# A change to a kernel

A Trainium2 kernel in raw Bass. Each change is traced through the code before it is run; then its result is given, and at the end why.

## The inputs

From the reference program:

~~~python
D_MODEL = 1024
BATCH = 1
SEQ = 256
DEPTH = 2
N_NSA_HEADS = 8
N_NSA_KV = 2
NSA_GROUP = N_NSA_HEADS // N_NSA_KV
N_SB_HEADS = 4
N_FOX_HEADS = 4
HEAD_DIM = D_MODEL // (N_NSA_HEADS + N_SB_HEADS + N_FOX_HEADS)
MIX_WIDTH = (N_NSA_HEADS + N_SB_HEADS + N_FOX_HEADS) * HEAD_DIM
ROPE_DIM = HEAD_DIM // 4
ROPE_THETA = 500000.0
CMP_BLOCK = 32
CMP_STRIDE = 16
CMP_HIDDEN = HEAD_DIM
SEL_BLOCK = 64
SEL_TOPK = 16
WINDOW = 512
Q_BLOCK = 128
SEL_Q_BLOCK = 32
MEM_LEN = 256
N_MEM_HEADS = 4
MEM_HEAD_DIM = 64
D_FF = 2816
CONV_WIDTH = 3
EPS = 1e-6
NSA_Q = N_NSA_HEADS * HEAD_DIM
NSA_KV = N_NSA_KV * HEAD_DIM
NSA_GATES = 3 * N_NSA_HEADS
SB_W = N_SB_HEADS * HEAD_DIM
FOX_W = N_FOX_HEADS * HEAD_DIM
IN_COLS = NSA_Q + 6 * NSA_KV + NSA_GATES + 3 * SB_W + 3 * FOX_W + N_FOX_HEADS
GRID_W = 64
CTX_LEN = 256
N_MIXERS = 2
RET_HEADS = 4
RET_QK_DIM = D_MODEL // RET_HEADS
RET_V_DIM = 2 * D_MODEL // RET_HEADS
RET_CHUNK = 128
DECAY_EXP_FWD = 5.0
DECAY_EXP_BWD = 5.5
def setup_inputs(seed=0):
    out = dict(first_inputs(seed))
    for name, value in second_inputs(seed + 1).items():
        if name != "x":
            out[name + "_2"] = value
    return out
def setup_inputs(seed=0):
    import zlib
    import numpy as np
    out = dict(_drawn_inputs(seed))
    spreads = {}
    factors = {'norm_mix': 3.144,
     'b_forget': 3.522,
     'cmp_pe_k': 8.0,
     'norm_cross': 8.0,
     'norm_mem': 8.0,
     'conv_b': 4.748,
     'norm_mix_2': 3.9,
     'norm_ffn_2': 6.535,
     'final_norm_2': 2.715}
    for name, (base, spread) in spreads.items():
        noise = np.random.default_rng([zlib.crc32(name.encode()), seed]).standard_normal(out[name].shape)
        drawn = base * np.exp(spread * noise) if base else spread * noise
        out[name] = __import__('jax').numpy.asarray(drawn.astype(out[name].dtype))
    for name, factor in factors.items():
        out[name] = (out[name] * factor).astype(out[name].dtype)
    return out
~~~

## The kernel

This version passes the check below. Parts that the changes do not touch are left out, as marked.

~~~python
import numpy as np
from contextlib import ExitStack
import concourse.bass as bass
from concourse import mybir
S = 256
D = 1024
KB = D // 128
DEPTH = 2
DH = 64
D_FF = 2816
FB = D_FF // 128
NC_BLK = 16
N_CMP = 15
CMP_L = 32
IN_COLS = 2844
EPS = 1e-6
NEG = -1e30
PIECE = 1024
RING = 8
LAG = 5
RET_HEADS = 4
FIRST = ["qkv", "mk", "out", "mq", "mv", "mo", "up", "down"]
ORDER = [8, 15, 9, 10, 0, 1, 2, 3, 16, 17, 4, 5, 11, 12, 18, 19, 6, 7, 13, 14, 20, 21]
MIX = len(ORDER) // 2
STAGES = [("qkv", 0, 2 * MIX, 0), ("mk", 0, 2, 0), ("out", 0, 8, 1), ("mq", 0, 2, 0), ("mv", 0, 2, 0), ("mo", 0, 2, 0),
# ... lines 26 to 32 stand in the diff
N_MOD = 48
def stage_table():
    table, r, p, j = [], 0, 0, 0
    for name, i, n, ada in STAGES:
        steps = n // 2
        with_ada = steps - 1 if name in INTO_X else steps
        table.append(dict(name=name, layer=i, n=n, ada=ada, steps=steps, r0=r, base=r + 2, p0=p, per=2 + ada, j0=j,
                          last_ada=ada if name not in INTO_X else 0))
# ... lines 41 to 45 left out
TABLE, N_STREAM = stage_table()
def next_piece(st, i, s):
    return i * st["per"] + (st["base"] + s * (st["per"] // 2))
def piece_place(st, i, s):
    if type(i) is int and i == 0:
        return st["r0"] + s
    return i * st["per"] + (st["base"] - st["per"] + s * (st["per"] // 2))
# ... lines 53 to 58 left out
V_MIX = _take(2 * KB)
# ... lines 60 to 66 left out
V_ADAB = _take(2 * 48)
# ... lines 68 to 71 left out
V_FINAL1 = _take(KB)
NV = _v[0]
# ... lines 74 to 76 left out
C_ID = _take(128)
# ... lines 78 to 120 left out
    for half, pos in enumerate((t // 64, t % 64)):
# ... lines 122 to 131 left out
        own = np.where(i >= j, np.exp(np.maximum(i - j, 0) * lf), 0) + np.where(j >= i, np.exp(np.maximum(j - i, 0) * lb), 0)
# ... lines 133 to 135 left out
class Chain:
    def __init__(self, eng, sem):
        self.eng, self.sem, self.n, self.i, self.per = eng, sem, 0, None, 0
    def value(self):
        return self.n if self.i is None else self.i * self.per + self.n
    def link(self, ins):
        ins.then_inc(self.sem, 1)
        self.n += 1
        self.eng.wait_ge(self.sem, self.value())
# ... lines 145 to 149 left out
def transformer(nc, xT_d, memT_d, ctxT_d, cond_d, stream_d, vecs_d, const_d, rope1_d, rope2_d, decay_d,
# ... lines 151 to 154 left out
    with ctx:
        def sb(name, shape, dt=F32):
            return ctx.enter_context(nc.sbuf_tensor(name, shape, dt))
        def sem(name):
            return ctx.enter_context(nc.semaphore(name))
        ring = sb("ring", [128, RING, PIECE])
        WH = sb("WH", [128, 2, PIECE], F32R)
# ... lines 162 to 169 stand in the diff
        rms = sb("rms", [128, S])
        rstd1 = sb("rstd", [128, S + 2])
        rstd = rstd1[:, 0:S]
        rstd_m = sb("rstd_m", [128, S])
        vecs = sb("vecs", [128, NV])
# ... lines 175 to 180 stand in the diff
        gwg = sb("gwg", [128, KB, 32])
        gates = sb("gates", [128, 2, 24])
# ... lines 183 to 203 left out
        modc = sb("modc", [128, 2 * KB])
        gs = sb("gs", [128, 6, KB])
# ... lines 206 to 208 left out
        def at(name, shape, kb, dt=F32):
            return nc.alloc_sbuf_tensor_at(name, shape, dt, offset=arena_at + kb * 1024)
# ... lines 211 to 233 left out
        Q2 = at("Q2", [128, 8, S], 0)
        G2 = at("G2", [128, 16, S], 8)
# ... lines 236 to 245 stand in the diff
        CU = at("CU", [128, KB, S + 2], 48)
        CV = at("CV", [128, KB, S], 58)
        ybuf = at("ybuf", [128, KB, S], 48)
        og = ybuf
        accs = ctx.enter_context(nc.psum_tensor("accs", [128, 4, 512], F32))
        projs = ctx.enter_context(nc.psum_tensor("projs", [128, 2, 512], F32))
        acc = [accs[:, i, :] for i in range(4)]
        proj = [projs[:, i, :] for i in range(2)]
        ob = [ctx.enter_context(nc.psum_tensor(f"ob{i}", [128, 512], F32)) for i in range(2)]
        misc = ob[1]
        ident = const[:, C_ID:C_ID + 128]
# ... lines 257 to 259 left out
        in_x, in_x2, in_mem, in_vec, in_ones, in_const, in_ctx = (
# ... lines 261 to 263 left out
        in_decay = [sem("in_decay0"), sem("in_decay1")]
        arrived = [sem(f"arrived{r}") for r in range(RING)]
        loaded = sem("loaded")
        consumed = sem("consumed")
        wh_ready = sem("wh_ready")
        mm_done = sem("mm_done")
        bank_free = [sem("bank_free0"), sem("bank_free1")]
        sq_ready, sq_used, rms_ready = sem("sq_ready"), sem("sq_used"), sem("rms_ready")
        t_ready, nh_ready, nl_ready = sem("t_ready"), sem("nh_ready"), sem("nl_ready")
# ... lines 273 to 278 left out
        swap_used, cos_done, rope_done = sem("swap_used"), sem("cos_done"), sem("rope_done")
# ... lines 280 to 289 left out
        tap_ready, silu_ready, prod_ready, fh_ready, fl2_ready = (
            sem(n) for n in ("tap_ready", "silu_ready", "prod_ready", "fh_ready", "fl2_ready"))
        in_cond, mod_ready, ret_sc, ret_w, ret_o, ret_g, ret_sq, ret_ms, ret_rms, ret_t, ret_h, ret_l = (
            sem(n) for n in ("in_cond", "mod_ready", "ret_sc", "ret_w", "ret_o", "ret_g", "ret_sq", "ret_ms", "ret_rms", "ret_t", "ret_h", "ret_l"))
# ... lines 294 to 299 stand in the diff
        vm_ready = sem("vm_ready")
        ret_q, ret_qs = sem("ret_q"), sem("ret_qs")
        ret_wh, ret_wl, ret_vh = sem("ret_wh"), sem("ret_wl"), sem("ret_vh")
# ... lines 303 to 335 left out
        def loop(eng, steps, step, chain=None, per=0, peel=0):
# ... lines 337 to 384 left out
        def _(act):
# ... lines 386 to 449 left out
            def square(src, m, kb):
                if kb >= 4:
                    act.wait_ge(sq_used, 8 * m + kb - 3)
                A(scr1[:, kb % 4, :], src[:, kb, :], ACT.Square).then_inc(sq_ready, 1)
            def squares(blocks):
                def go():
                    act.preload_act_table(ACT.Sqrt)
                    for kb in range(KB):
                        x_is(n["x"] + kb // blocks + 1)
                        square(x, n["norm"], kb)
                return go
            def root():
                act.wait_ge(sq_used, 8 * n["norm"] + 8)
                A(rms[:], misc[:, 0:S], ACT.Sqrt, bias=eps, scale=1.0 / D).then_inc(rms_ready, 1)
                n["norm"] += 1
# ... lines 465 to 475 left out
            def side_sums():
                act.wait_ge(sq_used, 8 * n["norm"] + 8)
                A(rms[:], misc[:, 0:S], ACT.Copy).then_inc(sum_ready, 1)
                n["norm"] += 1
            def raw_root():
                act.wait_ge(ms_done, n["raw"] + 1)
                A(rms[:], misc[:, S:2 * S], ACT.Sqrt, bias=eps, scale=1.0 / (32 * D)).then_inc(rms_ready, 1)
                n["raw"] += 1
# ... lines 484 to 495 left out
            def high(m, kb, shift=None, sel=0):
                act.wait_ge(t_ready, 8 * m + kb + 1)
                A(AH[:, kb, sel, :], scr2[:, kb % 4, :], ACT.Identity,
                  bias=0.0 if shift is None else shift[:, kb:kb + 1]).then_inc(nh_ready, 1)
# ... lines 500 to 572 left out
            for i in range(DEPTH):
# ... lines 574 to 602 left out
                def aside(step):
# ... lines 604 to 617 left out
                    if step == 4 and i == 0:
# ... lines 619 to 624 stand in the diff
                        act.wait_ge(gate_sum, i + 1)
                        A(gates[:], ob[0][:, 0:56].rearrange("p (t c) -> p t c", t=2)[:, :, 0:24], ACT.Sigmoid).then_inc(gates_ready, 1)
                        act.wait_ge(part_mm, 2 * i + 2)
                        A(csum[:], accs[:, 0:2, 0:DH], ACT.Copy).then_inc(part_ready, 1)
# ... lines 629 to 721 left out
                def last_rows(step, s):
                    if is_first(step) and s == 0:
                        up_silu(FB - 1)
                        upper(FB - 1, n["pair"] + FB)
# ... lines 726 to 732 stand in the diff
            K = DEPTH * len(FIRST)
            def second_ffn(k, layer):
                def swiglu(step, s):
                    if s == 0:
                        if is_first(step):
                            act.preload_act_table(ACT.Silu)
                        act.wait_ge(bank_free[0], step + (n["q"] + 2))
# ... lines 740 to 760 left out
            A(rms[:], prod[:], ACT.Sqrt, bias=eps, scale=1.0 / D).then_inc(rms_ready, 1)
            n["norm"] += 1
            act.wait_ge(mod_ready, 1)
            for kb in range(KB):
                high(n["scaled"], kb, shift=mod_of(0, 0))
# ... lines 766 to 811 stand in the diff
                act.wait_ge(ret_ms, h + 1)
                A(rms[:], proj[0][:, S:2 * S], ACT.Sqrt, bias=eps, scale=1.0 / (32 * 512)).then_inc(ret_rms, 1)
            def ret_quarters(h):
                act.wait_ge(ret_q, h + 1)
                A(rms[:], proj[0][:, 0:S], ACT.Copy).then_inc(ret_qs, 1)
# ... lines 817 to 844 stand in the diff
                    ret_root(RET_HEADS - 1)
                if step == 1:
                    ret_high(RET_HEADS - 1)
# ... lines 848 to 867 left out
        def _(dve):
# ... lines 869 to 990 left out
            def root(dst=None):
                dve.wait_ge(rms_ready, n["norm"] + 1)
                chain.link(V.reciprocal((dst or rstd)[:], rms[:]))
                n["norm"] += 1
            def scaled(m, src, gain, kb, by):
                if kb >= 4:
                    dve.wait_ge(nl_ready, 8 * m + kb - 3)
                V.scalar_tensor_tensor(out=scr2[:, kb % 4, :], in0=src[:, kb, :], scalar=gain[:, kb:kb + 1], in1=by[:],
                                       op0=ALU.mult, op1=ALU.mult).then_inc(t_ready, 1)
# ... lines 1000 to 1094 left out
            for i in range(DEPTH):
# ... lines 1096 to 1116 left out
                def sine(part, nb):
                    dve.wait_ge(in_swap[part % 2], 32 * (2 * i + part // 2 + 1))
                    V.tensor_tensor(cv[:, 0:nb, :], swapped[part % 2][:, 0:nb, :],
                                    rope1[:, 1, :].unsqueeze(1).to_broadcast([128, nb, S]), ALU.mult).then_inc(swap_used, 1)
                    dve.wait_ge(swap_used, 4 * i + part + 1)
                def turned_by(part, b0, nb):
                    dve.wait_ge(cos_done, 4 * i + part + 1)
                    V.tensor_tensor(P[:, b0:b0 + nb, :], P[:, b0:b0 + nb, :], cv[:, 0:nb, :], ALU.add).then_inc(rope_done, 1)
                    dve.wait_ge(rope_done, 4 * i + part + 1)
# ... lines 1126 to 1217 left out
                def taken(step):
                    dve.wait_ge(mm_done, TABLE[k0 + 6]["p0"] + 2 * step + 2)
                    V.tensor_tensor(us[:], (accs[:, 2:4, 0:S] if step % 2 else projs[:, :, 0:S]),
                                    rstd.unsqueeze(1).to_broadcast([128, 2, S]), ALU.mult).then_inc(taken_ready, 1)
                def up_taps(step):
                    cw = V_CW + i * 2 * FB * 3
                    dve.wait_ge(tap_ready, n["tap"] + step + 1)
                    chain.link(V.tensor_tensor(cv[:, :, 1:S], cv[:, :, 1:S], taps[:, :, 0:S - 1], ALU.add))
                    for s in range(2):
# ... lines 1227 to 1237 stand in the diff
                    for step in range(FB):
                        split(next_piece(st, step, 0) if step + 1 < FB else TABLE[k0 + 7]["r0"], st["p0"] + 2 * step + 2, 0)
                        if step and step + 1 < FB:
                            product(step - 1)
                        elif step:
                            dve.wait_ge(conv_ready, n["conv"] + 2 * step)
# ... lines 1244 to 1246 left out
                        split(next_piece(st, step, 1) if step + 1 < FB else TABLE[k0 + 7]["r0"] + 1, st["p0"] + 2 * step + 3, 1)
                        up_taps(step)
                up_stage(TABLE[k0 + 6])
# ... lines 1250 to 1267 stand in the diff
                          [(2, mod_of(1, 1), V_MIX2 + KB), (3, mod_of(1, 4), V_FFN2 + KB)]][part]
                for c, scale, gain in scales:
# ... lines 1270 to 1277 stand in the diff
            V.tensor_tensor(prod[:], ob[0][:, 0:S], rstd_m[:], ALU.mult).then_inc(both_ready, 1)
            root(rstd_m)
            chain.link(V.tensor_tensor(rstd_m[:], rstd_m[:], rstd[:], ALU.mult))
# ... lines 1281 to 1306 left out
            def sine(rot):
                dve.wait_ge(in_swap[rot % 2], 32 * 2 * DEPTH + 32 * (rot // 2 + 1))
                V.tensor_tensor(cv[:], swapped[rot % 2][:], rope2[:, 2 * S:4 * S].rearrange("p (a n) -> p a n", a=2), ALU.mult).then_inc(swap_used, 1)
                dve.wait_ge(swap_used, 4 * DEPTH + rot + 1)
            def turned_by(rot):
                what, h = (Q2, K2)[rot // 4], rot % 4
# ... lines 1313 to 1354 stand in the diff
                V.tensor_tensor(W2L, scr1, W2H[:, h, :, :].bitcast(F32), ALU.subtract).then_inc(ret_wl, 1)
            def gated(h):
# ... lines 1357 to 1361 left out
            def normed(h):
                dve.wait_ge(ret_rms, h + 1)
                chain.link(V.reciprocal(rstd[:], rms[:]))
                g4 = G2[:, 4 * h:4 * h + 4, :]
                V.tensor_tensor(g4, g4, rstd[:].unsqueeze(1).to_broadcast([128, 4, S]), ALU.mult).then_inc(ret_t, 1)
            def ret_low(h):
# ... lines 1368 to 1400 stand in the diff
                    normed(RET_HEADS - 1)
                if step == 2:
                    ret_low(RET_HEADS - 1)
# ... lines 1404 to 1511 left out
        def _(pe):
            T = nc.tensor
            n = dict(norm=0, split=0, raw=0, q=0, u=0, soft=0, o=0, bank=0)
            def mm(out, lhsT, rhs, start, stop):
                return T.matmul(out, lhsT, rhs, start=start, stop=stop, skip_group_check=True)
            def turn_over(count, bank=ob[0]):
                for _ in range(count):
                    mm(bank[:], still[:, 0:128], still[:], True, True)
# ... lines 1520 to 1532 left out
            def summed(half, squares=None):
                pe.wait_ge(sq_ready, 8 * n["norm"] + 4 * half + 4)
                for c in range(4):
                    mm(misc[32 * c:32 * c + 32, 0:S], ones[:, 0:32], scr[:, 4 * half + c, :] if squares is None else squares[:, c, :],
                       half == 0, half == 1).then_inc(sq_used, 1)
            def total():
                pe.wait_ge(sum_ready, n["raw"] + 1)
                mm(misc[:, S:2 * S], ones, rms[:], True, True).then_inc(ms_done, 1)
                n["raw"] += 1
            def make(k, hi, lo, w=S, fresh=False, after=None, raw=False, taken=None):
# ... lines 1543 to 1646 left out
                else:
                    if alone == 3:
                        step(1, (acc[2], acc[3]))
                        step(2, ago=1)
                    if st["steps"] > alone:
# ... lines 1652 to 1658 stand in the diff
                def step(i, first, amid=None):
                    for s in range(2):
                        pe.wait_ge(wh_ready, i * 2 + (st["p0"] + s + 1))
# ... lines 1662 to 1672 left out
                def last_step(i, first):
                    for s in range(2):
# ... lines 1675 to 1684 left out
                        if s == 0:
                            pe.wait_ge(consumed, piece_place(st, i, s) + 1)
                            for t in range(8):
                                ins = mm(half(t), lower(s, t), hi(i, s), False, False)
                            ins.then_inc(mm_done, 1)
                    pe.wait_ge(bank_done, n["bank"] + 4)
                    pe.sem_inc(mm_done, 1)
# ... lines 1692 to 1697 stand in the diff
                        after_first()
                    first = 1
                    if until:
# ... lines 1701 to 1703 left out
                        first = until[0]
                        until[1]()
                    if first < st["steps"] - 1:
# ... lines 1707 to 1717 stand in the diff
                both = (0, 64)
# ... lines 1719 to 1818 left out
            for i in range(DEPTH):
# ... lines 1820 to 1947 left out
                pe.wait_ge(bank_free[0], n["q"] + 1)
                pe.wait_ge(bank_free[1], n["q"] + 1)
                attend(units_memory(), between=memory_values)
# ... lines 1951 to 1957 stand in the diff
                add_gated(k + 1, gated - FB, FB)
            for bank in (misc, ob[0]):
# ... lines 1960 to 2010 stand in the diff
                ins.then_inc(ret_q, 1)
# ... lines 2012 to 2049 stand in the diff
            G0 = FB * DEPTH
            second_ffn(K + 5, G0 + FB)
            make(K + 7, XS(AHs), XS(ALs), S + 2, raw=True)
# ... lines 2053 to 2057 left out
    kb, nb = w.shape[0] // 128, w.shape[1] // 128
# ... lines 2059 to 2065 left out
def layout(inp):
    a = {k: np.asarray(v) for k, v in inp.items()}
    heads = np.arange(8).reshape(2, 4).T.reshape(-1)
# ... lines 2069 to 2079 left out
        blocks = np.concatenate([w[:, :512][:, perm_q]] + [w[:, c] for c in (qs, qf)] + [w[:, c][:, two] for c in (kc, ks, kw)]
                                + [w[:, c] for c in (ksb, kf, vc, vs, vw, vsb, vf)], 1)
# ... lines 2082 to 2105 left out
    for at, (name, i, n, per_step) in enumerate(STAGES):
        assert len(pieces[name, i]) == n, (name, len(pieces[name, i]), n)
        st, w = TABLE[at], pieces[name, i]
        stream[st["r0"]], stream[st["r0"] + 1] = w[0], w[1]
        for step in range(st["steps"]):
# ... lines 2111 to 2116 left out
    for at, name in ((V_MIX, "norm_mix"), (V_CROSS, "norm_cross"), (V_MEM, "norm_mem"), (V_FFN, "norm_ffn"),
                     (V_CW, "conv_w"), (V_CB, "conv_b"), (V_ADAB, "ada_b_2"),
                     (V_MIX2, "norm_mix_2"), (V_FFN2, "norm_ffn_2"), (V_CW2, "conv_w_2")):
# ... lines 2120 to 2129 left out
    f0 = IN_COLS - 4
# ... lines 2131 to 2135 left out
    return dict(xT=features_first(a["x"][0]), memT=features_first(a["mem"][0]), ctxT=features_first(a["ctx_2"][0]),
                cond=np.ascontiguousarray(np.stack([a["c_2"][0], a["c_ctx_2"]])), stream=stream, vecs=v, const=constants(), rope1=rope_first(), rope2=rope_second(), decay=decays().reshape(RET_HEADS, 128, 4 * S),
                gw=np.ascontiguousarray(gw), w1=np.ascontiguousarray(w1), w2=np.ascontiguousarray(w2))
# ... lines 2139 to 2149 left out
~~~

## The check

Each version is built for the chip and then run in the instruction-level simulator with its race detector on. The run must end, and the outputs must be finite and agree with the reference within bounds. A version can fail by a data race, a semaphore race, a deadlock, NaN or inf, wrong values, a read of memory that it has not written, or a refusal by the build. The simulator fills memory that was never written with NaN and refuses most reads of bytes that still belong to an earlier tile.

## Change 1, to the kernel above

~~~diff
--- before.py
+++ after.py
@@ -26,7 +26,7 @@
           ("up", 0, 2 * FB, 0), ("down", 0, FB, 1),
           ("qkv", 1, 2 * MIX, 0), ("mk", 1, 2, 0), ("out", 1, 8, 1), ("mq", 1, 2, 0), ("mv", 1, 2, 0), ("mo", 1, 2, 0),
           ("up", 1, 2 * FB, 0), ("down", 1, FB, 2),
-          ("rq", 0, 8, 0), ("rg", 0, 16, 0), ("rk", 0, 8, 2), ("rv", 0, 16, 2), ("ro", 0, 16, 2),
+          ("rq", 0, 8, 0), ("rk", 0, 8, 2), ("rg", 0, 16, 0), ("rv", 0, 16, 2), ("ro", 0, 16, 2),
           ("f13", 0, 2 * FB, 1), ("f2", 0, FB, 0),
           ("cx", 1, 16, 0), ("cb", 1, 8, 0), ("co", 1, 8, 0), ("f13", 1, 2 * FB, 0), ("f2", 1, FB, 0)]
 INTO_X = ("out", "mo", "down", "ro", "f2", "co")
@@ -162,8 +162,8 @@
         WL = sb("WL", [128, 2, PIECE], F32R)
         WX = sb("WX", [128, PIECE], F32R)
         x = sb("x", [128, KB, S])
-        AHs = sb("AH", [128, KB, 2, S + 2], F32R)
-        ALs = sb("AL", [128, KB, 2, S + 2], F32R)
+        both = sb("rows", [128, 2 * KB, 2, S + 2], F32R)
+        AHs, ALs = both[:, 0:KB, :, :], both[:, KB:2 * KB, :, :]
         AH, AL = AHs[:, :, :, 0:S], ALs[:, :, :, 0:S]
         scr = sb("scr", [128, 8, S])
         scr1, scr2 = scr[:, 0:4, :], scr[:, 4:8, :]
@@ -175,6 +175,7 @@
         const = sb("const", [128, NCONST])
         still = sb("still", [128, 512], BF16)
         identb = sb("identb", [128, 128], BF16)
+        identr = sb("identr", [128, 128], F32R)
         mqkb = sb("mqkb", [128, 128], BF16)
         mkqb = sb("mkqb", [128, 128], BF16)
         gw = sb("gw", [128, KB, 32])
@@ -236,10 +237,11 @@
         K2 = at("K2", [128, 8, 2 * S], 24)
         W2H = at("W2H", [128, RET_HEADS, 4, S], 24, F32R)
         W2L = WX[:].rearrange("p (a n) -> p a n", a=4)
-        V2H = at("V2H", [128, 4, 512], 40, F32R)
-        V2L = at("V2L", [128, 4, 512], 48, F32R)
+        tokH = at("tokH", [128, 4, D], 40, F32R)
+        tokL = at("tokL", [128, 4, D], 56, F32R)
+        TH, TL = AH[:, :, 0, :], AL[:, :, 0, :]
         GL = at("GL", [128, 16, S], 8, F32R)
-        GH = at("GH", [128, 16, S], 56, F32R)
+        GH = both[:, :, 1, 0:S]
         D2 = at("D2", [128, 2, 4 * S], 72)
         rope2 = at("rope2", [128, 4 * S], 56)
         ctxT = at("ctxT", [128, KB, S], 48)
@@ -294,6 +296,7 @@
         y_ready, out_done, ret_v = sem("y_ready"), sem("out_done"), sem("ret_v")
         both_ready = sem("both_ready")
         taken_ready = sem("taken_ready")
+        tok_mm, tok_high, tok_low, ret_sum = (sem(n) for n in ("tok_mm", "tok_high", "tok_low", "ret_sum"))
         sum_ready, ms_done, gl_ready, gate_sum, conv_ready = (
             sem(n) for n in ("sum_ready", "ms_done", "gl_ready", "gate_sum", "conv_ready"))
         bank_done = sem("bank_done")
@@ -619,6 +622,7 @@
                         raw_root()
                         act.wait_ge(in_const, 16)
                         A(identb[:], ident, ACT.Copy)
+                        A(identr[:], ident, ACT.Copy)
                         A(mqkb[:], const[:, C_MQK:C_MQK + 128], ACT.Copy)
                         A(mkqb[:], const[:, C_MKQ:C_MKQ + 128], ACT.Copy)
                     if step == 5:
@@ -726,7 +730,23 @@
                 if i == 0:
                     raw_norm(k0 + 7, vecs[:, V_MIX + KB:V_MIX + 2 * KB], 0, 2, evac=last_rows)
                 else:
-                    weights(k0 + 7, last_rows, peel=1, banks=False, tail=squares(2))
+                    def context(step):
+                        if step in (0, 1):
+                            act.wait_ge(in_ctx, 16)
+                            for kb in range(4 * step, 4 * step + 4):
+                                A(scr[:, kb, :], ctxT[:, kb, :], ACT.Square).then_inc(sq_ready, 1)
+                        if step == 3:
+                            side_sums()
+                        if step == 5:
+                            act.preload_act_table(ACT.Sqrt)
+                            raw_root()
+                        if step in (7, 9):
+                            act.wait_ge(mod_ready, 1)
+                            for kb in range(2 * step - 14, 2 * step - 10):
+                                high(n["scaled"], kb, shift=modc[:, 0:8], sel=1)
+                    weights(k0 + 7, last_rows, banks=False, tail=squares(2), after=context)
+                    n["split"] += 1
+                    n["scaled"] += 1
                     n["x"] += 4
                 n["pair"] += FB
                 n["conv"] += 2 * FB
@@ -766,46 +786,48 @@
             n["split"] += 1
             n["scaled"] += 1
             n["x"] += 8
-            def swap(rot, steps):
+            before_rot = n["q"]
+            def swap(rot):
                 what, h = (Q2, K2)[rot // 4], rot % 4
                 for s in range(2):
-                    act.wait_ge(bank_free[s], n["q"] + steps + 1)
+                    act.wait_ge(bank_free[s], before_rot + rot + 2)
                 act.wait_ge(swap_used, 4 * DEPTH + rot - 1)
                 for dst, src in ((0, 64), (64, 0)):
                     act.dma_start(swapped[rot % 2][dst:dst + 64, :, :], what[src:src + 64, 2 * h:2 * h + 2, 0:S]).then_inc(in_swap[rot % 2], 16)
-            def context(step):
-                if step in (0, 1):
-                    act.wait_ge(in_ctx, 16)
-                    for kb in range(4 * step, 4 * step + 4):
-                        square(ctxT, n["norm"], kb)
-                if step == 2:
-                    side_sums()
-                if step == 3:
-                    raw_root()
-                if step in (5, 7):
-                    for kb in range(2 * step - 10, 2 * step - 6):
-                        high(n["scaled"], kb, shift=modc[:, 0:8], sel=1)
             def queries(i, s):
                 A(Q2[:, i * 2 + s, :], proj[s][:, 0:S], ACT.Copy).then_inc(bank_free[s], 1)
                 if s == 0 and i:
-                    swap(i - 1, i)
-            weights(K, queries, after=context)
+                    swap(i - 1)
+            weights(K, queries, after=lambda step: None)
+            def keys(i, s):
+                A(K2[:, i * 2 + s, :], proj[s][:], ACT.Copy, scale=256 ** -0.5).then_inc(bank_free[s], 1)
+                if s == 0:
+                    swap(3 + i)
+            weights(K + 1, keys, after=lambda step: None)
+            def decayed_high(h):
+                act.wait_ge(ret_w, 2 * h + 2)
+                A(W2H[:, h, :, :], scr1, ACT.Copy).then_inc(ret_wh, 1)
+                if h + 2 < RET_HEADS:
+                    act.dma_start(D2[:, h % 2, :], decay_d[h + 2]).then_inc(in_decay[h % 2], 16)
             def gate(i, s):
                 A(G2[:, i * 2 + s, :], proj[s][:, 0:S], ACT.Silu).then_inc(bank_free[s], 1)
                 if s == 0 and i == 0:
-                    swap(3, 0)
+                    swap(7)
+            def tokens(step):
+                if 3 <= step <= 6:
+                    for m in (2 * step - 6, 2 * step - 5):
+                        act.wait_ge(tok_mm, m + 1)
+                        A(tokH[:, m // 2, 512 * (m % 2):512 * (m % 2) + 512], acc[m % 4], ACT.Copy).then_inc(tok_high, 1)
+                if step == 4:
+                    decayed_high(0)
             act.preload_act_table(ACT.Silu)
-            weights(K + 1, gate, after=lambda step: context(4 + step))
-            n["split"] += 1
-            n["scaled"] += 1
-            def keys(i, s):
-                A(K2[:, i * 2 + s, :], proj[s][:], ACT.Copy, scale=256 ** -0.5).then_inc(bank_free[s], 1)
-            weights(K + 2, keys, after=lambda step: swap(4 + step, step + 1))
-            def decayed_high(h):
-                act.wait_ge(ret_w, 2 * h + 2)
-                A(W2H[:, h, :, :], scr1, ACT.Copy).then_inc(ret_wh, 1)
+            weights(K + 2, gate, after=tokens)
+            def sum_high(h, half):
+                act.wait_ge(ret_sum, 2 * h + half + 1)
+                A(TH[:, 4 * half:4 * half + 4, :], accs[:, 2 * half:2 * half + 2, :].rearrange("p a (b n) -> p (a b) n", b=2),
+                  ACT.Copy).then_inc(ret_vh, 1)
             def ret_squares(h):
-                act.wait_ge(ret_o, h + 1)
+                act.wait_ge(mm_done, TABLE[K + 3]["p0"] + 4 * h + 4)
                 for b in range(2):
                     A(scr2[:, 2 * b:2 * b + 2, :].rearrange("p a n -> p (a n)"), ob[b][:], ACT.Square).then_inc(ret_sq, 1)
             def ret_root(h):
@@ -817,28 +839,22 @@
             def ret_high(h):
                 act.wait_ge(ret_t, h + 1)
                 A(GH[:, 4 * h:4 * h + 4, :], G2[:, 4 * h:4 * h + 4, :], ACT.Copy).then_inc(ret_h, 1)
-            def values(i, s):
+            def heads(i, s):
                 h, part = divmod(2 * i + s, 4)
                 if part == 3:
-                    for t in range(4):
-                        A(V2H[:, t, :], acc[t], ACT.Copy).then_inc(ret_vh, 1)
-            def heads(i, s):
-                h, part = divmod(2 * i + s, 4)
-                if part == 2 and h == 0:
-                    decayed_high(0)
-                if part == 3:
+                    ret_squares(h)
                     if h + 1 < RET_HEADS:
-                        decayed_high(h + 1)
-                    ret_squares(h)
-                if part == 0 and h:
-                    ret_quarters(h - 1)
-                    ret_root(h - 1)
-                if part == 1 and h:
-                    ret_high(h - 1)
-                if part == 2 and h in (1, 2):
-                    act.wait_ge(ret_w, 2 * h)
-                    act.dma_start(D2[:, (h + 1) % 2, :], decay_d[h + 1]).then_inc(in_decay[(h + 1) % 2], 16)
-            weights(K + 3, heads, before=values, after=lambda step: None, banks=False)
+                        sum_high(h + 1, 0)
+                        ret_quarters(h)
+                        ret_root(h)
+                        sum_high(h + 1, 1)
+                        if h + 2 < RET_HEADS:
+                            decayed_high(h + 2)
+                        ret_high(h)
+            sum_high(0, 0)
+            sum_high(0, 1)
+            decayed_high(1)
+            weights(K + 3, heads, after=lambda step: None, banks=False)
             def last_head(step):
                 if step == 0:
                     ret_quarters(RET_HEADS - 1)
@@ -1227,11 +1243,12 @@
                         j = step + s * FB + cw
                         V.scalar_tensor_tensor(out=cv[:, s, 2:S], in0=us[:, s, 0:S - 2], scalar=vecs[:, j:j + 1],
                                                in1=cv[:, s, 2:S], op0=ALU.mult, op1=ALU.add).then_inc(conv_ready, 1)
+                before = dict(n)
                 def product(step):
-                    dve.wait_ge(conv_ready, n["conv"] + 2 * step + 2)
-                    dve.wait_ge(silu_ready, n["silu"] + step + 1)
+                    dve.wait_ge(conv_ready, before["conv"] + 2 * step + 2)
+                    dve.wait_ge(silu_ready, before["silu"] + step + 1)
                     if step:
-                        dve.wait_ge(fl2_ready, n["gated"] + step)
+                        dve.wait_ge(fl2_ready, before["gated"] + step)
                     V.tensor_tensor(prod[:], cv[:, 0, :], cv[:, 1, :], ALU.mult).then_inc(prod_ready, 1)
                 def up_stage(st):
                     root()
@@ -1250,18 +1267,18 @@
                 def last_rows(step, s):
                     if is_first(step) and s == 0:
                         product(FB - 1)
-                weights(k0 + 7, last_rows, peel=True, banks=False, into_x=True, raw=None if i else (vecs[:, V_MIX + KB:V_MIX + 2 * KB], 0))
+                if i == 0:
+                    weights(k0 + 7, last_rows, peel=True, banks=False, into_x=True, raw=(vecs[:, V_MIX + KB:V_MIX + 2 * KB], 0))
                 n["tap"] += FB
                 n["conv"] += 2 * FB
                 n["pair"] += FB
                 n["silu"] += FB
                 n["gated"] += FB
             K = DEPTH * len(FIRST)
-            chain.link(V.tensor_tensor(modc[:], modc[:], vecs[:, V_ADAB:V_ADAB + 16], ALU.add))
             def biased(j0, j1):
                 chain.link(V.tensor_tensor(mod[:, j0:j1], mod[:, j0:j1], vecs[:, V_ADAB + j0:V_ADAB + j1], ALU.add))
             def modulations(part):
-                dve.wait_ge(consumed, TABLE[K + (0, 4, 7)[part]]["r0"])
+                dve.wait_ge(consumed, TABLE[K + (-1, 4, 7)[part]]["r0"])
                 biased((0, 16, 48)[part], (16, 48, 96)[part])
                 scales = [[(0, mod_of(0, 1), V_MIX2), (4, modc[:, 8:16], V_MIX2)],
                           [(1, mod_of(0, 4), V_FFN2)],
@@ -1270,8 +1287,24 @@
                     chain.link(V.scalar_tensor_tensor(out=gs[:, c, :], in0=scale, scalar=1.0, in1=vecs[:, gain:gain + KB],
                                                       op0=ALU.add, op1=ALU.mult))
                 dve.sem_inc(mod_ready, 1)
-            modulations(0)
-            chain.link(V.tensor_tensor(gs[:, 5, :], gs[:, 0, :], vecs[:, V_FINAL1:V_FINAL1 + KB], ALU.mult))
+            def context_low(*blocks):
+                for kb in blocks:
+                    low(n["split"], kb, sel=1, shift=modc[:, 0:8])
+            def context(step):
+                if step == 4:
+                    chain.link(V.tensor_tensor(modc[:], modc[:], vecs[:, V_ADAB:V_ADAB + 16], ALU.add))
+                    modulations(0)
+                    chain.link(V.tensor_tensor(gs[:, 5, :], gs[:, 0, :], vecs[:, V_FINAL1:V_FINAL1 + KB], ALU.mult))
+                if step == 6:
+                    root(rstd_m)
+                    dve.wait_ge(in_ctx, 16)
+                if step == 8:
+                    context_low(0, 1, 2, 3)
+                if step in (6, 8):
+                    for kb in range(2 * step - 12, 2 * step - 8):
+                        scaled(n["split"], ctxT, gs[:, 4, :], kb, rstd_m)
+            weights(K - 1, last_rows, into_x=True, after=context, ahead=lambda: context_low(4, 5, 6, 7))
+            n["split"] += 1
             root()
             chain.link(V.tensor_tensor(rstd_m[:], rstd[:], rstd[:], ALU.mult))
             dve.wait_ge(sq_used, 8 * n["norm"] + 8)
@@ -1313,42 +1346,26 @@
                 dve.wait_ge(cos_done, 4 * DEPTH + rot + 1)
                 V.tensor_tensor(what[:, 2 * h:2 * h + 2, 0:S], what[:, 2 * h:2 * h + 2, 0:S], cv[:], ALU.add).then_inc(rope_done, 1)
                 dve.wait_ge(rope_done, 4 * DEPTH + rot + 1)
-            def context(step):
+            def turns(step):
                 if step == 0:
                     dve.wait_ge(in_rope2, 16)
                     for kb in range(KB):
                         V.scalar_tensor_tensor(out=x[:, kb, :], in0=x[:, kb, :], scalar=vecs[:, V_FINAL1 + kb:V_FINAL1 + kb + 1], in1=rstd[:],
                                                op0=ALU.mult, op1=ALU.mult).then_inc(x_ready, 1)
                     n["x"] += KB
-                if 3 <= step <= 6:
+                if 3 <= step <= 10:
                     turned_by(step - 3)
-                if 2 <= step <= 5:
+                if 2 <= step <= 9:
                     sine(step - 2)
-                if step == 3:
-                    root(rstd_m)
-                    dve.wait_ge(in_ctx, 16)
-                if step in (6, 8):
-                    for kb in range(2 * step - 12, 2 * step - 8):
-                        low(n["split"], kb, sel=1, shift=modc[:, 0:8])
-                if step in (4, 6):
-                    for kb in range(2 * step - 8, 2 * step - 4):
-                        scaled(n["split"], ctxT, gs[:, 4, :], kb, rstd_m)
-            weights(K, after=context)
-            weights(K + 1, after=lambda step: context(4 + step))
-            n["split"] += 1
-            def keys(step):
-                if step >= 1:
-                    sine(step + 3)
-                    turned_by(step + 3)
-            weights(K + 2, after=keys)
-            n["q"] += 4 + 8 + 4
+            weights(K, after=turns)
+            weights(K + 1, after=lambda step: turns(4 + step))
             def decayed(h):
                 dve.wait_ge(ret_sc, h + 1)
                 dve.wait_ge(in_decay[h % 2], 16 * (h // 2 + 1))
                 if h:
                     dve.wait_ge(ret_wl, h)
                 for b in range(2):
-                    V.tensor_tensor(scr1[:, 2 * b:2 * b + 2, :].rearrange("p a n -> p (a n)"), proj[b],
+                    V.tensor_tensor(scr1[:, 2 * b:2 * b + 2, :].rearrange("p a n -> p (a n)"), proj[b] if h else ob[b][:],
                                     D2[:, h % 2, 512 * b:512 * b + 512], ALU.mult).then_inc(ret_w, 1)
             def decayed_low(h):
                 dve.wait_ge(ret_wh, h + 1)
@@ -1368,33 +1385,43 @@
                 dve.wait_ge(ret_h, h + 1)
                 V.tensor_tensor(GL[:, 4 * h:4 * h + 4, :], G2[:, 4 * h:4 * h + 4, :], GH[:, 4 * h:4 * h + 4, :].bitcast(F32),
                                 ALU.subtract).then_inc(ret_l, 1)
-            def values(i, s):
-                h, part = divmod(2 * i + s, 4)
-                if part == 3:
-                    if h == 0:
-                        decayed_low(0)
-                    for t in range(4):
-                        dve.wait_ge(ret_vh, 4 * h + t + 1)
-                        V.tensor_tensor(V2L[:, t, :], acc[t], V2H[:, t, :].bitcast(F32), ALU.subtract).then_inc(ret_v, 1)
+            def tokens(step):
+                turns(8 + step)
+                if 3 <= step <= 6:
+                    for m in (2 * step - 6, 2 * step - 5):
+                        dve.wait_ge(tok_high, m + 1)
+                        own = slice(512 * (m % 2), 512 * (m % 2) + 512)
+                        V.tensor_tensor(tokL[:, m // 2, own], acc[m % 4], tokH[:, m // 2, own].bitcast(F32), ALU.subtract).then_inc(tok_low, 1)
+                if step == 4:
+                    decayed(0)
+                if step == 5:
+                    decayed_low(0)
+            weights(K + 2, after=tokens)
+            n["q"] += 4 + 4 + 8
+            def sum_low(h, half):
+                dve.wait_ge(ret_vh, 2 * h + half + 1)
+                own = slice(4 * half, 4 * half + 4)
+                V.tensor_tensor(TL[:, own, :], accs[:, 2 * half:2 * half + 2, :].rearrange("p a (b n) -> p (a b) n", b=2),
+                                TH[:, own, :].bitcast(F32), ALU.subtract).then_inc(ret_v, 1)
             def heads(i, s):
                 h, part = divmod(2 * i + s, 4)
-                if h == 0:
-                    if part == 1:
-                        sine(7)
-                        turned_by(7)
-                    if part == 2:
-                        decayed(0)
+                if part == 0:
+                    if h + 1 < RET_HEADS:
+                        decayed_low(h + 1)
+                    if h:
+                        ret_low(h - 1)
                 if part == 3:
-                    if h + 1 < RET_HEADS:
-                        decayed(h + 1)
                     gated(h)
                     if h + 1 < RET_HEADS:
-                        decayed_low(h + 1)
-                if part == 0 and h:
-                    normed(h - 1)
-                if part == 1 and h:
-                    ret_low(h - 1)
-            weights(K + 3, heads, before=values, after=lambda step: None)
+                        sum_low(h + 1, 0)
+                        normed(h)
+                        sum_low(h + 1, 1)
+                        if h + 2 < RET_HEADS:
+                            decayed(h + 2)
+            sum_low(0, 0)
+            sum_low(0, 1)
+            decayed(1)
+            weights(K + 3, heads, after=lambda step: None)
             modulations(1)
             def last_head(step):
                 if step == 0:
@@ -1652,7 +1679,7 @@
                         with pe.Fori(alone, st["steps"]) as i:
                             step(i)
                 n["q"] += st["steps"]
-            def add(k, hi, lo, after_first=None, until=None, third_bank=None):
+            def add(k, hi, lo, after_first=None, until=None, third_bank=None, after=None):
                 st = TABLE[k]
                 def half(t):
                     return acc[t // 2][:, t % 2 * S:t % 2 * S + S]
@@ -1692,6 +1719,15 @@
                     n["bank"] += 4
                 if st["steps"] == 1:
                     last_step(0, True)
+                elif after:
+                    for i in range(st["steps"] - 1):
+                        step(i, i == 0)
+                        if i == 0 and after_first:
+                            after_first()
+                        if until and i + 1 == until[0]:
+                            until[1]()
+                        after(i)
+                    last_step(st["steps"] - 1, False)
                 else:
                     step(0, True)
                     if after_first:
@@ -1707,11 +1743,11 @@
                         with pe.Fori(first, st["steps"] - 1) as i:
                             step(i, False)
                     last_step(st["steps"] - 1, False)
-            def add_gated(k, done, blocks, third_bank=None):
+            def add_gated(k, done, blocks, third_bank=None, after=None):
                 pe.wait_ge(fl2_ready, done + 2)
                 add(k, lambda s0, s: FH[:, s0 * 2 + s, :], lambda s0, s: FL[:, s0 * 2 + s, :],
                     after_first=lambda: pe.wait_ge(fl2_ready, done + blocks - 2),
-                    until=(blocks // 2 - 1, lambda: pe.wait_ge(fl2_ready, done + blocks), None), third_bank=third_bank)
+                    until=(blocks // 2 - 1, lambda: pe.wait_ge(fl2_ready, done + blocks), None), third_bank=third_bank, after=after)
             def attend(units, before=None, fill=0, between=None, free=None):
                 u0, U = n["u"], len(units)
                 softs = [n["soft"] + sum(w["kind"] != "stick" for w in units[:v + 1]) for v in range(U)]
@@ -1951,7 +1987,14 @@
                 pe.wait_ge(ol_ready, n["o"])
                 add(k0 + 5, lambda s0, s: AH[:, s0 * 2 + s, 0, :], lambda s0, s: AL[:, s0 * 2 + s, 0, :])
                 make(k0 + 6, M(AH), M(AL), raw=True, taken=FB * i)
-                add_gated(k0 + 7, FB * i, FB, lambda: pe.wait_ge(taken_ready, FB * i + FB))
+                def context(step):
+                    if step in (1, 2):
+                        summed(step - 1)
+                    if step == 2:
+                        n["norm"] += 1
+                    if step == 4:
+                        total()
+                add_gated(k0 + 7, FB * i, FB, lambda: pe.wait_ge(taken_ready, FB * i + FB), context if i == DEPTH - 1 else None)
             K = DEPTH * len(FIRST)
             def second_ffn(k, gated):
                 make(k, XS(AHs), XS(ALs), S + 2, raw=True)
@@ -1960,51 +2003,46 @@
                 for kb in range(KB):
                     sum_squares(kb, bank)
                 n["norm"] += 1
-            n["split"] += 1
+            n["split"] += 2
             turn_over(18, acc[3])
-            def context(step):
-                if step in (1, 2):
-                    summed(step - 1, scr1)
-                if step == 2:
-                    n["norm"] += 1
-                if step == 3:
-                    total()
-            make(K, X(AH), X(AL), fresh=True, after=context)
-            make(K + 1, X(AH), X(AL), after=lambda step: context(4 + step))
-            n["split"] += 1
-            pe.wait_ge(nl_ready, 8 * n["split"])
-            make(K + 2, XM(AH), XM(AL), 2 * S)
             def ret_scores(h):
                 if h == 0:
+                    pe.wait_ge(rope_done, 4 * DEPTH + 8)
+                elif h == 1:
                     for s in range(2):
                         pe.wait_ge(bank_free[s], n["q"] + 1)
-                    pe.wait_ge(rope_done, 4 * DEPTH + 8)
                 else:
                     pe.wait_ge(ret_w, 2 * h)
-                if h >= 2:
                     pe.wait_ge(ret_rms, h - 1)
+                banks = proj if h else (ob[0], ob[1])
                 for jt in range(4):
                     for c in range(2):
-                        ins = mm(proj[jt // 2][:, jt % 2 * S:jt % 2 * S + S], K2[:, 2 * h + c, 128 * jt:128 * jt + 128], Q2[:, 2 * h + c, :],
+                        ins = mm(banks[jt // 2][:, jt % 2 * S:jt % 2 * S + S], K2[:, 2 * h + c, 128 * jt:128 * jt + 128], Q2[:, 2 * h + c, :],
                                  c == 0 and jt % 2 == 0, c == 1)
                 ins.then_inc(ret_sc, 1)
-            def ret_out(h):
-                pe.wait_ge(ret_wl, h + 1)
-                if h:
-                    pe.wait_ge(ret_g, h)
-                for jt in range(4):
-                    pe.wait_ge(ret_vh, 4 * h + jt + 1)
-                    for b in range(4):
-                        out, rows = ob[b // 2][:, b % 2 * S:b % 2 * S + S], V2H[:, jt, 128 * b:128 * b + 128]
-                        mm(out, rows, W2H[:, h, jt, :], b % 2 == 0 and jt == 0, False)
-                        mm(out, rows, W2L[:, jt, :], False, False)
-                    pe.wait_ge(ret_v, 4 * h + jt + 1)
-                    for b in range(4):
-                        out, rows = ob[b // 2][:, b % 2 * S:b % 2 * S + S], V2L[:, jt, 128 * b:128 * b + 128]
-                        ins = mm(out, rows, W2H[:, h, jt, :], False, jt == 3)
-                ins.then_inc(ret_o, 1)
+            def tokens(step):
+                if step == 3:
+                    ret_scores(0)
+                if 3 <= step <= 6:
+                    for m in (2 * step - 6, 2 * step - 5):
+                        t, own = m // 2, slice(128 * (m // 2 % 2), 128 * (m // 2 % 2) + 128)
+                        if m >= 4:
+                            pe.wait_ge(tok_low, m - 3)
+                        for c in range(4):
+                            kb, out = 4 * (m % 2) + c, acc[m % 4][:, 128 * c:128 * c + 128]
+                            mm(out, AH[:, kb, t // 2, own], identr[:], c == 0, False)
+                            ins = mm(out, AL[:, kb, t // 2, own], identr[:], False, c == 3)
+                        ins.then_inc(tok_mm, 1)
+            def ret_sums(h, f0, f1):
+                for f in range(f0, f1):
+                    out, own = acc[f // 2][:, f % 2 * S:f % 2 * S + S], slice(128 * f, 128 * f + 128)
+                    for jt in range(4):
+                        mm(out, tokH[:, jt, own], W2H[:, h, jt, :], f % 2 == 0 and jt == 0, False)
+                        mm(out, tokH[:, jt, own], W2L[:, jt, :], False, False)
+                        ins = mm(out, tokL[:, jt, own], W2H[:, h, jt, :], False, jt == 3)
+                if f1 % 4 == 0:
+                    ins.then_inc(ret_sum, 1)
             def ret_norm(h):
-                pe.wait_ge(ret_w, 2 * min(h + 1, RET_HEADS - 1) + 2)
                 pe.wait_ge(ret_sq, 2 * h + 2)
                 for b in range(4):
                     ins = mm(proj[0][32 * b:32 * b + 32, 0:S], ones[:, 0:32], scr2[:, b, :], True, True)
@@ -2012,38 +2050,42 @@
             def ret_total(h):
                 pe.wait_ge(ret_qs, h + 1)
                 mm(proj[0][:, S:2 * S], ones, rms[:], True, True).then_inc(ret_ms, 1)
-            st = TABLE[K + 3]
-            for p in range(16):
-                h, part = divmod(p, 4)
-                s = p % 2
-                pe.wait_ge(wh_ready, st["p0"] + p + 1)
-                if part == 0 and h:
-                    pe.wait_ge(ret_v, 4 * h)
-                for c in range(2):
-                    for t in range(4):
-                        own = slice(128 * (t % 2), 128 * (t % 2) + 128)
-                        rows = WH[:, s, 512 * c:512 * c + 512]
-                        mm(acc[t], AH[:, 2 * part + c, t // 2, own], rows, part == 0 and c == 0, False)
-                        mm(acc[t], AL[:, 2 * part + c, t // 2, own], rows, False, False)
-                if part == 1 and h:
+            make(K, X(AH), X(AL), fresh=True, after=lambda step: None)
+            make(K + 1, XM(AH), XM(AL), 2 * S)
+            make(K + 2, X(AH), X(AL), after=tokens)
+            def ret_values(h):
+                st = TABLE[K + 3]
+                for part in range(4):
+                    p, s = 4 * h + part, part % 2
+                    pe.wait_ge(wh_ready, st["p0"] + p + 1)
+                    if part == 0 and h:
+                        pe.wait_ge(ret_g, h)
+                    if part in (0, 2):
+                        pe.wait_ge(ret_v, 2 * h + part // 2 + 1)
+                    for c in range(2):
+                        for b in range(4):
+                            out, rows = ob[b // 2][:, b % 2 * S:b % 2 * S + S], WH[:, s, 512 * c + 128 * b:512 * c + 128 * b + 128]
+                            mm(out, rows, TH[:, 2 * part + c, :], part == 0 and c == 0 and b % 2 == 0, False)
+                            mm(out, rows, TL[:, 2 * part + c, :], False, False)
+                    pe.wait_ge(consumed, piece_place(st, p // 2, s) + 1)
+                    for c in range(2):
+                        for b in range(4):
+                            out, rows = ob[b // 2][:, b % 2 * S:b % 2 * S + S], WL[:, s, 512 * c + 128 * b:512 * c + 128 * b + 128]
+                            ins = mm(out, rows, TH[:, 2 * part + c, :], False, part == 3 and c == 1)
+                    ins.then_inc(mm_done, 1)
+            pe.wait_ge(tok_low, 8)
+            for h in range(RET_HEADS):
+                pe.wait_ge(ret_wl, h + 1)
+                ret_sums(h, 0, 4)
+                if h:
+                    ret_norm(h - 1)
+                ret_sums(h, 4, 6)
+                if h:
                     ret_total(h - 1)
-                pe.wait_ge(consumed, piece_place(st, p // 2, s) + 1)
-                for c in range(2):
-                    for t in range(4):
-                        own = slice(128 * (t % 2), 128 * (t % 2) + 128)
-                        ins = mm(acc[t], AH[:, 2 * part + c, t // 2, own], WL[:, s, 512 * c:512 * c + 512], False, part == 3 and c == 1)
-                ins.then_inc(mm_done, 1)
-                if p == 2:
-                    ret_scores(0)
-                if part == 0 and h:
-                    ret_norm(h - 1)
-                if part == 3:
-                    if h + 1 < RET_HEADS:
-                        ret_scores(h + 1)
-                    else:
-                        pe.wait_ge(ret_w, 2 * RET_HEADS)
-                        turn_over(6, proj[1])
-                    ret_out(h)
+                ret_sums(h, 6, 8)
+                if h + 1 < RET_HEADS:
+                    ret_scores(h + 1)
+                ret_values(h)
             pe.wait_ge(ret_l, RET_HEADS - 1)
             add(K + 4, lambda s0, s: GH[:, s0 * 2 + s, :], lambda s0, s: GL[:, s0 * 2 + s, :],
                 after_first=lambda: ret_norm(RET_HEADS - 1), until=(6, lambda: pe.wait_ge(ret_l, RET_HEADS), lambda: ret_total(RET_HEADS - 1)))
~~~

### Trace

1. Hunks in order.
 - STAGES: `rk` moves ahead of `rg`.
 - AH and AL become views of one tensor `rows`; `identr` is new.
 - `V2H`/`V2L` become `tokH`/`tokL` (arena 40 and 56). `TH`/`TL` are row set 0 of AH/AL; `GH` is row set 1 of `both`.
 - Semaphores `tok_mm`, `tok_high`, `tok_low`, `ret_sum` are new.
 - ACT: context norm moves into the last `down`; rk, rg and heads are rewritten.
 - DVE: `product` uses `before`; the context and `modulations(0)` move into `down`; tokens and sums are new.
 - PE: `add` gains `after`; tokens, `ret_sums` and `ret_values` replace values and outputs.

2. Arena. `tokH` is 4·1024·4 = 16 KiB, 40..56; `tokL` is 56..72; `D2` is 72..80. `tokH` covers `ctxT` (48..56) and `tokL` covers `rope2` (56..60). `ctxT` is last read by DVE `scaled` in `down`, long before `tokH` is written at rg step 3. For `rope2`, `turns(8+step)` gives `sine(7)` at rg step 1 and `turned_by(7)`, which waits for `cos_done`, at step 2; `tokL` is first written on DVE at step 3. No overlap in time. `both` has the size of the old pair; the growth is 512 bytes for `identr`.

3. Ada columns ready for `modulations(0)`? With ada only on steps before the last of INTO_X stages: out 3, down 10, out 3 make 16 before the second `down`. Part 0 needs columns 0..16, and `TABLE[K-1]["r0"]` names that start. Part 1 needs 48: 16 + 20 + 8 + 16 = 60 by `ro`. The `modc` add stands ahead of the wait. By step 4 the `down` matmuls of earlier steps have passed PE's `consumed` wait, and DVE's splits wait on `wh_ready`, which ACT raises after its wait on `mm_done`, so out1's pieces lie behind it, as far as the printed split call shows. Bytes later written to `mod` are other columns.

4. Context norm in `down` (11 steps). ACT squares all eight blocks into `scr` at steps 0 and 1; PE `summed(0)`, `summed(1)` follow at 1 and 2; `side_sums` at 3 waits `8*n["norm"]+8`; `total()` at 4; `raw_root` at 5; DVE `root(rstd_m)` at 6. DVE then scales 0..3 into `scr2`, whose squares PE has read. ACT `high` at 7, DVE `low` and `scaled` 4..7 at 8 (waiting `nl_ready`), ACT `high` at 9, DVE `ahead` lows. Each waits only on an earlier or equal step of the other engine.

5. Counters. ACT and PE each raise `norm` once and `raw` once. The tail `squares(2)` reads `n["norm"]` when it runs. On DVE `root(rstd_m)` adds 1 before the later `8*n["norm"]+8`, matching one more group in front. Splits: PE adds 2 at once, so rk needs no second wait. `before = dict(n)` keeps `product(FB-1)` right although `weights(K-1)` now follows the increments.

6. PE `add` with `after`: i = 0..9, `after_first` at 0, `until` at i+1 = 10, then `last_step(10)`. `fl2_ready` of done+20 covers blocks 18, 19 at i = 9; blocks 20, 21 fall under done+22. Equal to the loop it replaces.

7. Swaps. `bank_free` carries an offset of one (PE waits `n["q"] + 1` for all freed). `before_rot + rot + 2` is therefore rot+1 steps freed: rot 3 at key step 0 wants four steps, rot 7 at gate step 0 wants eight, all earlier ACT copies. `swap_used >= 4*DEPTH+rot-1` is `sine(rot-2)`, issued by DVE one step earlier. Pool's cosine code is not printed.

8. Tokens. m = 0,1 at step 3 write acc[0], acc[1]; m = 4 at step 5 reuses acc[0] and waits `tok_low` 1; m = 7 waits 4. lhsT `AH[:, kb, t//2, own]` [128 features, 128 tokens] against `identr` gives tokens by features; both are F32R. Does start only at c == 0 spoil columns 128..511? The Trainium skill's PSUM page says a starting matmul clears the bank's bits and a later one overwrites where a bit is clear, so each column group begins afresh. ACT copies, then DVE reads after `tok_high`: never together on one bank.

9. Scores 0 use `ob` at rg step 3 after `rope_done` 4·DEPTH+8, reached in DVE's step 2. `decayed(0)` at step 4 reads them; `decayed_high(0)` overwrites K2 head 0 only after `ret_w` 2, which follows `ret_sc`. DVE lows of m = 2,3 precede `decayed(0)`, and ACT copies them before waiting for it; no cycle. `decayed(1)` waits `ret_wl` 1 before reusing `scr1`.

10. Sums, h = 0. `ret_sums(0,0,4)` fills acc 0,1 and raises `ret_sum`; f1 = 6 raises nothing; f1 = 8 raises again. ACT reads banks 0,1 while PE fills 2,3, then DVE after `ret_vh`. `TH` overwrites AH set 0 only after PE finished rg, PE order plus `ret_sum`. W2L: `decayed_low(1)` at part 0 follows `sum_low(0,1)`, hence both `ret_sum` counts, hence all readers.

11. Values. `ob` = sum over features of weight columns times `TH`, `TL`; the product is the old one reassociated, with the low·low term omitted as before. `ret_v` 1 guards parts 0,1 and 2 guards parts 2,3. Rewriting `ob` at h ≥ 1 waits `ret_g` h, and `ret_norm(h-1)` already waited for `ret_sq` 2h.

12. Cycle at part 3, h = 1? ACT: squares(1), sum_high(2,0), quarters(1), root(1), sum_high(2,1), decayed_high(3), high(1). PE: ret_sums(2) first half (needs `ret_wl` 3, from DVE part 0), ret_norm(1), f 4..5, total, f 6..7, scores(3) needing `ret_w` 6 and `ret_rms` 2. DVE: gated, sum_low, normed, sum_low, decayed(3). Every wait names an earlier item, and `ret_values(2)` comes after all of them.

13. Removed waits. `ret_norm` lost its `ret_w` wait: at h, PE has passed `ret_wl` h+1, so proj has been read by `decayed(h)`. `ret_o` is no longer raised; `ret_squares` now waits `mm_done` p0+4h+4. The opening of `gated` is left out; its wait is not seen. At part 3 of h = 3 only squares run on ACT and only `gated` on DVE; `last_head` does the rest on both engines; `ret_l` 3 comes from part 0 of h = 3.

14. `GH` in row set 1: the token transposes were the last readers of it, finished before `tok_low` 8. `both = (0, 64)` in the PE body is local, and `GH` is formed outside. The loading of `ctxT`, WX's other users and `ahead` are not printed.

15. No fault is found in the printed lines. The riskiest access is `sum_high(h+1, ·)` overwriting `TH`; it closes with `act.wait_ge(ret_sum, 2 * h + half + 1)`, since PE raises it after `ret_values(h)`. What remains is the unprinted `gated` and the load of `ctxT`. The forecast is a pass.

Verdict before the run: it passes the check (chance of passing: 72 in 100).

### Result

The version passed the check. It also gave the right result on a Trainium2 chip.

## Why change 1 passed

A near version deadlocked:

~~~text
DeadlockException: Deadlock detected!
simulate(): machine quiescent with 41 timeline(s) still parked — deadlock:
  core 0 I-10297: parked on SemWait { wait: SyncWait { sync_type: semaphore, id: 126, ant_name: Some("wh_ready"), wait_mode: sem_ge_imm, wait_value: Some(190), wait_reg: None }, receive_overhead_ns: 29 }
  core 0 I-103
~~~

From that version to this one:

~~~diff
--- before.py
+++ after.py
@@ -1244,9 +1244,10 @@
                         V.scalar_tensor_tensor(out=cv[:, s, 2:S], in0=us[:, s, 0:S - 2], scalar=vecs[:, j:j + 1],
                                                in1=cv[:, s, 2:S], op0=ALU.mult, op1=ALU.add).then_inc(conv_ready, 1)
+                before = dict(n)
                 def product(step):
-                    dve.wait_ge(conv_ready, n["conv"] + 2 * step + 2)
-                    dve.wait_ge(silu_ready, n["silu"] + step + 1)
+                    dve.wait_ge(conv_ready, before["conv"] + 2 * step + 2)
+                    dve.wait_ge(silu_ready, before["silu"] + step + 1)
                     if step:
-                        dve.wait_ge(fl2_ready, n["gated"] + step)
+                        dve.wait_ge(fl2_ready, before["gated"] + step)
                     V.tensor_tensor(prod[:], cv[:, 0, :], cv[:, 1, :], ALU.mult).then_inc(prod_ready, 1)
                 def up_stage(st):
~~~

The change moves the last `down` stage's DVE splits, `weights(K - 1, last_rows, ...)`, below `n["conv"] += 2 * FB`, `n["silu"] += FB` and `n["gated"] += FB`. `last_rows` calls `product(FB - 1)`, and a closure reads `n` when it runs. The line that keeps it right is `before = dict(n)`, taken in the loop body before the increments.

With FB = 22, `product(21)` should wait for `conv_ready` at the old count plus 2·21 + 2 = 44, exactly what the second `up` raises. In the near version it reads `n["conv"]` already 44 higher, so it waits for the old count plus 88. The printed increments of `conv_ready` are DVE's own, in `up_taps`; any further ones would come later on the same DVE queue, so the wait is never met. `silu_ready` and `fl2_ready` are 22 too high as well.

The printed part of the message names only `wh_ready` at 190, and no engine. Each layer has 22+2+8+2+2+2+44+22 = 104 pieces, so the second `down` starts at p0 = 186, and i = 1, s = 1 gives 2 + 186 + 1 + 1 = 190, the value for which PE waits in step 1 of that stage. Likely DVE is parked in `product(21)` and ACT in `upper`, so no further weights are split. The rule comes from the code: a wait must use the counter value of its own stage.

The trace in hindsight. The forecast was right. Step 5 decided it: `before = dict(n)` keeps `product(FB-1)` right although `weights(K-1)` follows the increments, which is the very line whose absence deadlocked the near version. The step did not work out the value, 44 against 88 above the old count. Steps 3, 7 and 13 rested partly on left-out lines: the split call, Pool's cosine code and the opening of `gated`. The pass, in the simulator and on the chip, settles for this version the doubts left open over `gated` and the load of `ctxT`.

To carry over. When a call moves below the lines that advance its stage's counters, check every closure it reaches that reads those counters at call time; each wait must keep the base from before the increments, or it can ask for increments that cannot come before the wait itself has passed.
